# A change to a kernel

A Trainium2 kernel in Tile. Each change is traced through the code before it is run; then its result is given, and at the end why.

## The inputs

From the reference program:

~~~python
D_MODEL = 1024
BATCH = 1
SEQ = 2048
DEPTH = 1
CHUNK = 64
D_MIX = D_MODEL
D_ATT = D_MIX // 2
N_ATT_HEADS = 8
ATT_HEAD_DIM = D_ATT // N_ATT_HEADS
LEFT_CHUNKS = 8
BAND = (LEFT_CHUNKS + 1) * CHUNK
REL_CLIP = 128
D_GLA_V = D_MIX - D_ATT
N_GLA_HEADS = 4
D_GLA_K = D_GLA_V // 2
GLA_HEAD_K = D_GLA_K // N_GLA_HEADS
GLA_HEAD_V = D_GLA_V // N_GLA_HEADS
GLA_LOW_RANK = 16
GLA_TAU = 16.0
D_PLE = 256
LN_EPS = 1e-5
RMS_EPS = 1e-6
DEEPNORM_ALPHA = (2.0 * DEPTH) ** 0.25
DEEPNORM_BETA = (8.0 * DEPTH) ** -0.25
D_IN_PROJ = 4 * D_ATT + 2 * D_GLA_K + 2 * D_GLA_V + GLA_LOW_RANK
kernel_name = "hymba_chunked_attn_gla_deepnorm"
_first_inputs = setup_inputs
_narrow_inputs = setup_inputs
~~~

The reference program's inputs, by name, type and shape:

~~~text
x: float32 [1, 2048, 1024]
p: float32 [1, 1, 2048, 256]
ln_in_g: float32 [1024]
ln_in_b: float32 [1024]
w_in: float32 [1, 1024, 3600]
w_gla_gate: float32 [1, 16, 256]
b_gla_gate: float32 [1, 256]
rel_bias: float32 [1, 8, 257]
gla_norm_g: float32 [1, 4, 128]
w_out: float32 [1, 1024, 1024]
w_ple: float32 [1, 256, 1024]
w_ple_gate: float32 [1, 1024, 1024]
b_ple_gate: float32 [1, 1024]
ln_g: float32 [1, 1024]
ln_b: float32 [1, 1024]
~~~

## The kernel

This version passes the check below. Parts that the changes do not touch are left out, as marked.

~~~python
import heapq
from contextlib import ExitStack
import numpy as np
import concourse.bacc as bacc
import concourse.bass as bass
import concourse.tile as tile
from concourse import mybir
from concourse._compat import with_exitstack
from concourse.bass_utils import run_bass_kernel_spmd
import concourse._compat as _compat
def _quiet(msg, *args, **kwargs):
    kwargs.pop("level", None)
_compat.warn_once_per_call_stack = _quiet
_compat.log.warn_once_per_call_stack = _quiet
try:
    bass.log.warn_once_per_call_stack = _quiet
except Exception:
    pass
F32 = mybir.dt.float32
F32R = mybir.dt.float32r
I32 = mybir.dt.int32
AF = mybir.ActivationFunctionType
OP = mybir.AluOpType
AX = mybir.AxisListType
NEG = -1e30
ALPHA = 2.0 ** 0.25
NU = 61
DELAY = 1
NL = 2
LN_EPS = 1e-5
RMS_EPS = 1e-6
TAU_INV = 1.0 / 16.0
QSCALE = 0.125
@with_exitstack
def hymba_layer_kernel(
    ctx: ExitStack,
    tc: tile.TileContext,
    x: bass.AP,
    p: bass.AP,
    wi: bass.AP,
    wv: bass.AP,
    wo: bass.AP,
    wpg: bass.AP,
    wple: bass.AP,
    vec: bass.AP,
    lnrow: bass.AP,
    relr: bass.AP,
    wgate: bass.AP,
    out: bass.AP,
):
    nc = tc.nc
    seq = x.shape[0]
    NSB = seq // 1024
    base = ctx.enter_context(tc.tile_pool(name="base", bufs=1))
    pool_w = ctx.enter_context(tc.tile_pool(name="pool_w", bufs=8))
    pool_r = ctx.enter_context(tc.tile_pool(name="pool_r", bufs=2))
    pool_u = ctx.enter_context(tc.tile_pool(name="pool_u", bufs=NU))
    pool_p = ctx.enter_context(tc.tile_pool(name="pool_p", bufs=5))
    pool_t = ctx.enter_context(tc.tile_pool(name="pool_t", bufs=4))
    small = ctx.enter_context(tc.tile_pool(name="small", bufs=4))
    dram = ctx.enter_context(tc.tile_pool(name="dram", bufs=1, space=bass.MemoryType.DRAM))
    pproj = ctx.enter_context(tc.tile_pool(name="pproj", bufs=2, space=bass.MemoryType.PSUM))
    ptp = ctx.enter_context(tc.tile_pool(name="ptp", bufs=1, space=bass.MemoryType.PSUM))
    def U(name, dt=F32):
        return pool_u.tile([128, 512], dt, name=name, tag="u")
# ... lines 66 to 69 left out
    def defer(n, fn, heap=pend):
        clock["n"] += 1
        heapq.heappush(heap, (clock["t"] + n, clock["n"], fn))
    def run_pend(limit, heap=pend):
        while heap and heap[0][0] <= limit:
            heapq.heappop(heap)[2]()
    def step(sd):
        try:
            w = next(sd["gen"])
            sd["due"] += (1 if w is None else w) * sd["scale"]
            sd["done"] += 1
            if sd["done"] == sd["limit"]:
                sd["over"] = True
        except StopIteration:
            sd["over"] = True
    def tick():
        clock["t"] += 1
        run_pend(clock["t"])
        run_pend(clock["t"], lazy)
        for sd in list(sides):
            while not sd["over"] and sd["due"] <= clock["t"]:
                step(sd)
    def set_side(gen, scale=1.0, delay=0.0, limit=None, carry=False):
        sides.append({"gen": gen, "scale": scale, "due": clock["t"] + 1 + delay, "done": 0,
                      "limit": limit, "over": False, "carry": carry})
    def end_sides(every=False):
        for sd in list(sides):
            while not sd["over"] and (every or not sd["carry"]):
                step(sd)
        sides[:] = [sd for sd in sides if not sd["over"]]
    def end_pend():
        run_pend(1 << 60)
# ... lines 102 to 104 left out
    ident = base.tile([128, 128], F32, name="ident")
    anti = base.tile([128, 128], F32, name="anti")
    jp = U("jp", I32)[:, 0:128]
    nc.gpsimd.iota(jp, pattern=[[1, 128]], base=0, channel_multiplier=-1)
    nc.gpsimd.tensor_scalar(ident, jp, 0.0, None, op0=OP.is_equal)
    nc.vector.tensor_scalar(anti, jp, 0.0, None, op0=OP.is_lt)
    nc.vector.memset(anti[64:128, 0:64], 0.0)
    vecs = base.tile([128, 30], F32, name="vecs")
    nc.sync.dma_start(vecs, vec)
    lng, lnb = vecs[:, 0:8], vecs[:, 8:16]
    gnorm, bgate = vecs[:, 24:28], vecs[:, 28:30]
    hbpg = base.tile([128, 8], F32, name="hbpg")
    nc.vector.tensor_scalar(hbpg, vecs[:, 16:24], 0.5, None, op0=OP.mult)
    nhalf = base.tile([128, 8], F32, name="nhalf")
    nc.vector.memset(nhalf, -0.5)
    state = [[base.tile([128, 128], F32, name=f"st{s}_{i}") for i in range(2)] for s in range(2)]
    for s in range(2):
        nc.vector.memset(state[s][0], 0.0)
    wgt = base.tile([128, 256], F32R, name="wgt")
    def copy_split(src, hi, lo, lo_eng):
        nc.vector.tensor_copy(hi, src)
        lo_eng.tensor_tensor(lo, src, hi.bitcast(F32), op=OP.subtract)
    def rstd_of(var, eps, n):
        v1 = small.tile([128, 4], F32, name="v1")
        nc.vector.tensor_scalar(v1[:, :n], var, eps, None, op0=OP.add)
        r = small.tile([128, 4], F32, name="rstd")
        nc.gpsimd.tensor_tensor(r[:, :n], v1[:, :n], nhalf[:, :n], op=OP.pow)
        return r
    def x_load(sb, g, blocks=range(4)):
        xs = []
        for b in blocks:
            t0 = sb * 1024 + g * 512 + b * 128
            xs.append([U("x"), U("x")])
            for hf in range(2):
                nc.sync.dma_start(xs[-1][hf], x[t0:t0 + 128, hf * 512:(hf + 1) * 512])
        return xs
    def pair_stat(sts):
        mv = small.tile([128, 2, 2], F32, name="bmv2")
        for b, st in enumerate(sts):
            nc.vector.bn_aggr(mv[:, b, :], st)
        return mv, rstd_of(mv[:, :, 1], LN_EPS, 2)
    def pair_nm(mv, r):
        nm = small.tile([128, 2], F32, name="nmr2")
        nc.vector.scalar_tensor_tensor(nm, mv[:, :, 0], -1.0, r[:, 0:2], op0=OP.mult, op1=OP.mult)
        return nm
    def x_stat(xs, blocks):
        sts = []
        for b in blocks:
            st = small.tile([128, 2, 6], F32, name="bst")
            for i, h in enumerate(xs[b]):
                nc.vector.bn_stats(st[:, i, :], h)
            sts.append(st)
            yield
        mr = pair_stat(sts)
        yield
        nm = pair_nm(*mr)
        yield mr[1], nm
    def x_half(t, r, nm, b, eng):
        if eng is nc.scalar:
            nc.scalar.activation(t, t, AF.Identity, bias=nm[:, b:b + 1], scale=r[:, b:b + 1])
        else:
            eng.tensor_scalar(t, t, r[:, b:b + 1], nm[:, b:b + 1], op0=OP.mult, op1=OP.add)
    def x_norm(xs, on_act=False):
        for b in range(4):
            st = small.tile([128, 2, 6], F32, name="bst")
            for i, h in enumerate(xs[b]):
                nc.vector.bn_stats(st[:, i, :], h)
            mv = small.tile([128, 2], F32, name="bmv")
            nc.vector.bn_aggr(mv, st)
            r = rstd_of(mv[:, 1:2], LN_EPS, 1)
            yield
            if on_act:
                nm = small.tile([128, 1], F32, name="nmr")
                nc.vector.scalar_tensor_tensor(nm, mv[:, 0:1], -1.0, r[:, 0:1], op0=OP.mult, op1=OP.mult)
            for t in xs[b]:
                if on_act:
                    nc.scalar.activation(t, t, AF.Identity, bias=nm, scale=r[:, 0:1])
                else:
                    nc.vector.tensor_scalar(t, t, mv[:, 0:1], r[:, 0:1], op0=OP.subtract, op1=OP.mult)
            yield
    def ln_T(g, xs, pst, blocks=range(4)):
        c0 = blocks[0] * 128
        c = slice(c0, c0 + 128 * len(blocks))
        for k in range(8):
            ps = pst()
            for b in blocks:
                nc.tensor.transpose(ps[:, b * 128:(b + 1) * 128],
                                    xs[b][k // 4][:, (k % 4) * 128:(k % 4 + 1) * 128], ident)
            t = U("t")
            nc.scalar.activation(t[:, c], ps[:, c], AF.Identity, bias=lnb[:, k:k + 1], scale=lng[:, k:k + 1])
            if c0 == 0:
                hT_hi[k][g] = U("hh", F32R)
                hT_lo[k][g] = U("hl", F32R)
            copy_split(t[:, c], hT_hi[k][g][:, c], hT_lo[k][g][:, c],
                       nc.vector if k % 2 or len(blocks) < 4 else nc.gpsimd)
            yield
    order = []
    wt = {}
    def w_tile(pool, dt, i, name, tag="w"):
        n = order[i].shape[1] * order[i].shape[2]
        return pool.tile([128, 1088], dt, name=name, tag=tag)[:, 0:n].rearrange(
            "p (k c) -> p k c", c=order[i].shape[2])
    def w_load(i, pool=pool_r, tag="r"):
        if i >= len(order) or i in wt:
            return
        wt[i] = w_tile(pool, F32, i, "wraw", tag)
        nc.sync.dma_start(wt[i], order[i])
    def w_split(i, part=None):
        if i not in wt or isinstance(wt[i], tuple) and len(wt[i]) == 2:
            return
        if part != "lo":
            raw = wt[i]
            hi = w_tile(pool_w, F32R, i, "whi")
            if part == "act":
                nc.scalar.activation(hi, raw, AF.Copy)
            else:
                nc.vector.tensor_copy(hi, raw)
            wt[i] = (raw, hi, None)
        if part in (None, "lo"):
            raw, hi, _ = wt[i]
            lo = w_tile(pool_w, F32R, i, "wlo")
            nc.gpsimd.tensor_tensor(lo, raw, hi.bitcast(F32), op=OP.subtract)
            wt[i] = (hi, lo)
    def w_next(i):
        w_split(i)
        w_load(i + 2)
    def w_done(i):
        del wt[i]
        defer(DELAY, lambda: w_next(i + 4), lazy)
    def gemm(i, ks, c0, rhs, evac, last, cols=slice(0, 512), ps=None, lo_last=False):
        w_split(i)
        hi, lo = wt[i]
        if ps is None:
            ps = pproj.tile([128, 512], F32, name="proj")
        n = 3 * ks
        j = 0
        job = [[(k, hi, 0), (k, hi, 1), (k, lo, 0)] for k in range(ks)]
        if lo_last:
            job = [j[:2] for j in job] + [j[2:] for j in job]
# ... lines 244 to 251 left out
        if evac:
            defer(1, lambda: evac(ps))
    def h_rhs(g):
        return lambda k: (hT_hi[k][g], hT_lo[k][g])
    AQ, AK, AV, AG, GQ, GK, GV, GG = 0, 4, 8, 12, 16, 18, 20, 24
    for sb in range(NSB):
# ... lines 258 to 267 left out
    def take(n):
        c = cur[0]
        cur[0] += n
        return list(range(c, c + n))
    def load_rows():
        rows = []
        for i in range(2):
            for hf in range(2):
                t = pool_p.tile([128, 640], F32, name="rows", tag="p")
                nc.sync.dma_start(t[:, 0:512], bass.AP(
                    tensor=lnrow.tensor, offset=lnrow.offset + i * 1024 + hf * 512,
                    ap=[[0, 128], [1, 512]]))
                rows.append(t[:, 0:512])
        return rows
    def ln_store(sb, g, b, hf, y, rows, eng, mul=None):
        (mul or nc.vector).tensor_tensor(y, y, rows[hf], op=OP.mult)
        eng.tensor_tensor(y, y, rows[2 + hf], op=OP.add)
        ln_put(sb, g, b, hf, y)
    def ln_put(sb, g, b, hf, y):
        t0 = sb * 1024 + g * 512 + b * 128
        nc.sync.dma_start(out[t0:t0 + 128, hf * 512:(hf + 1) * 512], y)
    def ln_out(sb, g, rows, ys, pst):
        for b in range(4):
            st = small.tile([128, 2, 6], F32, name="bst")
            pss = []
            for hf in range(2):
                ps = pst()
                for k in range(4):
                    nc.tensor.transpose(ps[:, k * 128:(k + 1) * 128],
                                        ys[hf * 4 + k][:, b * 128:(b + 1) * 128], ident)
                nc.vector.bn_stats(st[:, hf, :], ps)
                pss.append(ps)
                yield
            mv = small.tile([128, 2], F32, name="bmv")
            nc.vector.bn_aggr(mv, st)
            nm = small.tile([128, 1], F32, name="nmu")
            nc.vector.tensor_scalar(nm, mv[:, 0:1], -1.0, None, op0=OP.mult)
            y = [U("ysb"), U("ysb")]
            for hf in range(2):
                nc.scalar.activation(y[hf], pss[hf], AF.Identity, bias=nm)
            r = rstd_of(mv[:, 1:2], LN_EPS, 1)
            yield
            yield
            for hf in range(2):
                nc.vector.scalar_tensor_tensor(y[hf], y[hf], r[:, 0:1], rows[hf],
                                               op0=OP.mult, op1=OP.mult)
                nc.gpsimd.tensor_tensor(y[hf], y[hf], rows[2 + hf], op=OP.add)
                ln_put(sb, g, b, hf, y[hf])
            yield
    def ln_last(sb, g, rows, ys, pst):
        st = [small.tile([128, 8, 6], F32, name="bst8") for _ in range(4)]
        y = [[U("ysb"), U("ysb")] for _ in range(4)]
        pss = {}
        def part(b, ks, ps):
            c = lambda k: slice(k % 4 * 128, k % 4 * 128 + 128)
            for k in ks:
                nc.tensor.transpose(ps[:, c(k)], ys[k][:, b * 128:(b + 1) * 128], ident)
            for k in ks:
                nc.vector.bn_stats(st[b][:, k, :], ps[:, c(k)])
        sc = {}
        def scale(b0):
            mv, r = pair_stat(st[b0:b0 + 2])
            nm = pair_nm(mv, r)
            for b in range(2):
                sc[b0 + b] = mv[:, b, 0:1], r[:, b:b + 1], nm[:, b:b + 1]
        def norm(b, hf):
            src = pss[b] if hf else y[b][0]
            nc.scalar.activation(y[b][hf], src, AF.Identity, bias=sc[b][2], scale=sc[b][1])
        def fin(b, hf, eng, mul=None):
            norm(b, hf)
            ln_store(sb, g, b, hf, y[b][hf], rows, eng, mul)
        def fin_v(b, hf):
            src = pss[b] if hf else y[b][0]
            t = y[b][hf]
            nc.vector.scalar_tensor_tensor(t, src, sc[b][0], rows[hf], op0=OP.subtract, op1=OP.mult)
            nc.vector.scalar_tensor_tensor(t, t, sc[b][1], rows[2 + hf], op0=OP.mult, op1=OP.add)
            ln_put(sb, g, b, hf, t)
        for b in range(4):
            ps = pst(0)
            part(b, range(4), ps)
            nc.scalar.activation(y[b][0], ps, AF.Copy)
            yield 3
        yield 2
        for b in range(2):
            pss[b] = pst(0)
            part(b, range(4, 6), pss[b])
            yield 1
        yield 9
        for b in range(2):
            part(b, range(6, 8), pss[b])
            yield 1.5
        scale(0)
        yield 3
        fin(0, 1, nc.gpsimd)
        fin(0, 0, nc.gpsimd)
        yield 1
        for b in range(2, 4):
            pss[b] = pst(b - 2)
            part(b, range(4, 6), pss[b])
        fin(1, 0, nc.gpsimd, nc.gpsimd)
        yield 3.5
        fin(1, 1, nc.gpsimd)
        yield 2
        yield 100
        for b in range(2, 4):
            part(b, [6], pss[b])
        for b in range(2, 4):
            part(b, [7], pss[b])
        scale(2)
        fin_v(2, 1)
        fin_v(3, 1)
        norm(3, 0)
        norm(2, 0)
        ln_store(sb, g, 2, 0, y[2][0], rows, nc.vector)
        ln_store(sb, g, 3, 0, y[3][0], rows, nc.gpsimd, nc.gpsimd)
    def silu_evac(ps, k, g, first):
        t = U("t")
        nc.scalar.activation(t, ps, AF.Tanh, scale=0.5)
        if first:
            mix[k][g] = U("mix")
            nc.vector.scalar_tensor_tensor(mix[k][g], t, 1.0, ps, op0=OP.add, op1=OP.mult)
        else:
            nc.vector.scalar_tensor_tensor(t, t, 1.0, ps, op0=OP.add, op1=OP.mult)
            nc.vector.scalar_tensor_tensor(mix[k][g], t, 0.5, mix[k][g], op0=OP.mult, op1=OP.mult)
    Fd = dram.tile([8, 128, 768], F32, name="relrows")
    khist = dram.tile([4, 2, 128, 512], F32, name="khist")
    vhist = dram.tile([2, 4, 2, 2, 128, 512], F32, name="vhist")
    def rel_load():
        ext = pool_t.tile([128, 6, 256], F32, name="ext", tag="t").rearrange("p a b -> p (a b)")[0:8, 0:768]
        nc.sync.dma_start(ext[:, 511:767], relr[:, 0:256])
        return ext
    def rel_rows(ext):
        nc.vector.memset(ext[:, 767:768], 0.0)
        nc.vector.tensor_copy(ext[:, 0:511], ext[:, 511:512].to_broadcast([8, 511]))
        nc.scalar.dma_start(Fd, ext[:, None, :].to_broadcast([8, 128, 768]))
    def gla_phase(sb):
        es = ExitStack()
        gps = es.enter_context(tc.tile_pool(name="glaps", bufs=1, space=bass.MemoryType.PSUM))
        glrT = [U("glrT", F32R), U("glrT", F32R)]
        for t in glrT:
            nc.gpsimd.memset(t.bitcast(F32), 0.0)
        antib = anti.bitcast(I32)[:, None, :].to_broadcast([128, 2, 128])
        att = []
        ps_tp = lambda: ptp.tile([128, 512], F32, name="tp")
        ps_kv = lambda: gps.tile([128, 512], F32, name="kvp")
        ins = {}
        def ev_q(u):
            def ev(ps):
                ins[u, "q"] = U("gq")
                nc.scalar.activation(ins[u, "q"], ps, AF.Copy, scale=QSCALE)
            return ev
        def ev_k(u):
            def ev(ps):
                ins[u, "k"] = U("gk")
                nc.scalar.activation(ins[u, "k"], ps, AF.Copy)
            return ev
        def gemm_v(i, u, b0, lo_last=False, last=False):
            g = u % 2
            w_split(i)
            w_split(i + 1)
            nw = max(256, order[i].shape[2])
            W = [wt[i + n] if nw > 256 else [t.rearrange("p (k a) c -> p k (a c)", a=2) for t in wt[i + n]]
# ... lines 430 to 435 left out
            for b in (b0, b0 + 1):
                if nw > 256 or b == b0:
                    ps = pproj.tile([128, 512], F32, name="proj")
                c0 = 0 if nw > 256 else b % 2 * 256
                job = [[(k, hT_hi, 0), (k, hT_lo, 0), (k, hT_hi, 1)] for k in range(8)]
                if lo_last:
# ... lines 442 to 449 left out
                if nw > 256:
                    defer(1, lambda ps=ps, b=b: ev_vg(ps, u, b))
            if last:
                w_done(i)
                w_done(i + 1)
            if nw == 256:
                v = ins[u, "v"][b0 // 2].rearrange("p b c -> p (b c)")
                defer(1, lambda: nc.scalar.activation(v, ps, AF.Copy))
        def ev_vg(ps, u, b):
            v, gl = ins[u, "v"][b // 2][:, b % 2, :], ins[u, "g"]
            nc.scalar.activation(v, ps[:, 0:256], AF.Copy)
            nc.scalar.activation(gl[:, b * 16:b * 16 + 16], ps[:, 256:272], AF.Copy)
            if b == 3:
                defer(3, lambda: ev_g(u % 2, gl))
        def ev_g(g, gl):
            p2 = ps_kv()
            for b in range(4):
                nc.tensor.transpose(p2[0:16, b * 128:(b + 1) * 128], gl[:, b * 16:b * 16 + 16], ident)
            hl = glrT[g]
            nc.scalar.activation(hl[0:16, :], p2[0:16, :], AF.Copy)
            nc.scalar.activation(hl[64:80, :], p2[0:16, :], AF.Copy)
            nc.vector.tensor_tensor(hl[32:48, :], p2[0:16, :], hl[0:16, :].bitcast(F32), op=OP.subtract)
        def state_split(s, i):
            for h in range(2):
                r, c = slice(64 * h, 64 * h + 64), slice(128 * h, 128 * h + 128)
                copy_split(state[s][i][r, :], sd[i][0][r, c], sd[i][1][r, c], nc.vector)
        def unit(s, g):
# ... lines 477 to 479 left out
            eL, en, L, qf, kf, kd, qp = (U(n) for n in ("eL", "en", "L", "qf", "kf", "kd", "qp"))
            b3 = lambda t: t.rearrange("p (b t) -> p b t", b=4)
            def heads(dst, e, eng):
                for h in range(2):
                    r = slice(64 * h, 64 * h + 64)
                    eng.tensor_tensor(dst[r, :, h, :], b3(q)[r], b3(e)[r], op=OP.mult)
            c8 = lambda t: t.rearrange("p (c t) -> p c t", t=64)
            c42 = lambda t: t.rearrange("p (b c t) -> p b c t", c=2, t=64)
            z = ps_kv()
            nc.tensor.matmul(z, lhsT=wgt[:, s * 128:(s + 1) * 128], rhs=glrT[g], start=True, stop=True)
            bg = bgate[:, s:s + 1]
            yield 1
            nc.scalar.activation(eL, z, AF.Abs, bias=bg)
            nc.scalar.activation(eL, eL, AF.Exp, scale=-1.0)
            vh = [U("gvh", F32R).rearrange("p (b c) -> p b c", c=256) for _ in range(2)]
            vl = [U("gvl", F32R).rearrange("p (b c) -> p b c", c=256) for _ in range(2)]
            for i in range(2):
                copy_split(v[i], vh[i], vl[i], nc.gpsimd)
            nc.vector.tensor_scalar(en, z, bg, 0.0, op0=OP.add, op1=OP.min)
            yield 2
            nc.scalar.activation(eL, eL, AF.Ln, bias=1.0)
            yield 2.2
            nc.vector.tensor_tensor(en, en, eL, op=OP.subtract)
            nc.vector.tensor_tensor_scan(L, mask, en, 0.0, OP.mult, OP.add)
            yield 1.5
            nc.scalar.activation(eL, L, AF.Exp, scale=TAU_INV)
            nc.scalar.activation(en, L, AF.Exp, scale=-TAU_INV)
            Le = c42(L)[:, :, :, 63]
            W = small.tile([128, 4, 2], F32, name="W")
            nc.vector.tensor_tensor(W[:, :, 0], Le[:, :, 0], Le[:, :, 1], op=OP.add)
            nc.vector.tensor_copy(W[:, :, 1], Le[:, :, 1])
            dA = small.tile([128, 4, 2], F32, name="dA")
            yield 1.2
            kn = pool_t.tile([128, 6, 256], F32, name="kn", tag="t").rearrange(
                "p a b -> p (a b)")[:, 0:768].rearrange("p (b a t) -> p b a t", b=4, a=3)
            nc.vector.tensor_tensor(c42(kd), W[:, :, :, None].to_broadcast([128, 4, 2, 64]), c42(L),
                                    op=OP.subtract)
            nc.vector.tensor_tensor(kn[:, :, 1, :], Le[:, :, 0:1].to_broadcast([128, 4, 64]),
                                    c42(L)[:, :, 0, :], op=OP.subtract)
            nc.scalar.activation(dA[:, :, 0], W[:, :, 0], AF.Exp, scale=TAU_INV)
            nc.scalar.activation(dA[:, :, 1], Le[:, :, 0], AF.Exp, scale=TAU_INV)
            heads(qd[0], eL, nc.vector)
            nc.gpsimd.tensor_tensor(qf, q, eL, op=OP.mult)
            yield 1.5
            nc.scalar.activation(kn[:, :, 1, :], kn[:, :, 1, :], AF.Exp, scale=TAU_INV)
            nc.scalar.activation(kd, kd, AF.Exp, scale=TAU_INV)
            nc.vector.tensor_tensor(kn[:, :, 0:3:2, :], c42(k), c42(en), op=OP.mult)
            heads(qd[1], en, nc.gpsimd)
            yield 1.5
            nc.vector.tensor_tensor(kn[:, :, 1, :], kn[:, :, 1, :], c42(k)[:, :, 0, :], op=OP.mult)
            nc.vector.tensor_tensor(kd, kd, k, op=OP.mult)
            nc.gpsimd.tensor_tensor(kf, k, eL, op=OP.mult)
            yield 1.5
            nc.vector.tensor_copy(c42(qp)[:, :, 0, :], c42(qf)[:, :, 0, :])
            nc.vector.tensor_tensor(c42(qp)[:, :, 1, :], c42(qf)[:, :, 1, :],
                                    dA[:, :, 1:2].to_broadcast([128, 4, 64]), op=OP.mult)
            qs = U("qsh", F32R), U("qsl", F32R)
            copy_split(qp, *qs, nc.gpsimd)
            if g == 0:
                state_split(s, 0)
# ... lines 540 to 543 left out
            nc.scalar.activation(kdT[0], p2, AF.Copy)
            nc.vector.tensor_tensor(kdT[1], p2, kdT[0].bitcast(F32), op=OP.subtract)
            yield 2
            def scores(bp):
                C, N = [gps.tile([128, 2, 2, 128], F32, name=f"CN{i}") for i in range(2)]
# ... lines 549 to 556 left out
                C = C.rearrange("p b a (h t) -> p b a h t", h=2)
                for h in range(2):
                    A = att[bp][:, h]
# ... lines 560 to 563 left out
            def mid(bp):
                for bb in range(2):
# ... lines 566 to 578 left out
                    for h in range(2):
                        r = slice(64 * h, 64 * h + 64)
                        nc.vector.scalar_tensor_tensor(sn[r, :], so[r, :], dA[r, b, 0:1],
                                                       kvp[r, h * 128:(h + 1) * 128], op0=OP.mult, op1=OP.add)
                    if g == 0 or b < 3:
                        state_split(s, (b + 1) % 2)
# ... lines 585 to 589 left out
            O = [gps.tile([128, 4, 128], F32, name=f"O{h}") for h in range(2)]
# ... lines 591 to 593 left out
        def tail(s, g, O):
# ... lines 595 to 599 left out
            for h in range(2):
                ss = small.tile([128, 4], F32, name="ss")
                nc.vector.tensor_reduce(ss, sq[h], axis=AX.X, op=OP.add)
                nc.vector.tensor_scalar(ss, ss, 1.0 / 128.0, None, op0=OP.mult)
                rs.append(rstd_of(ss, RMS_EPS, 4))
            yield 3
            for h in range(2):
# ... lines 607 to 609 left out
            for h in range(2):
                p2 = gps.tile([128, 4, 128], F32, name=f"O{h}").rearrange("p a b -> p (a b)")
# ... lines 612 to 620 left out
        def four(idx, s, g):
            u = 2 * s + g
            for b0 in (0, 2):
                gemm_v(idx[0], u, b0, last=(g == 1 and b0 == 2))
            gemm(idx[2], 8, 0, h_rhs(g), ev_q(u), g == 1)
            gemm(idx[3], 8, 0, h_rhs(g), ev_k(u), g == 1)
        def head(idx):
            names = ("O0", "O1", "tp")
            n = [0]
            def bank():
                n[0] += 1
                m = names[n[0] % 3]
                return ps_tp() if m == "tp" else gps.tile([128, 4, 128], F32, name=m).rearrange(
                    "p a b -> p (a b)")
            pss = [gps.tile([128, 4, 128], F32, name=f"CN{i}").rearrange("p a b -> p (a b)")
                    for i in range(2)]
            lo, hi = slice(0, 256), slice(256, 512)
            E = mybir.EngineType
            xs = edge["x0"]
            def side():
                yield from ln_T(0, xs, bank, range(2, 4))
                for b0 in (0, 2):
                    for v in x_stat(edge["x"], (b0, b0 + 1)):
                        pass
                    yield
                    for b in range(2):
                        for hf in range(2):
                            x_half(edge["x"][b0 + b][hf], *v, b, nc.scalar)
                    yield
                wgr = gate.pop()
                for r in (0, 32, 64):
                    r = slice(r, r + 16)
                    nc.vector.tensor_copy(wgt[r, :], wgr[r, :])
                nc.vector.tensor_tensor(wgt[r, :], wgr[r, :], wgt[r, :].bitcast(F32), op=OP.subtract)
                rel_rows(edge.pop("ext"))
                for _ in ln_T(1, edge["x"], bank):
                    yield 2
            with tc.manual_schedule(engines={E.DVE, E.Activation, E.Pool}):
                st = x_stat(xs, (0, 1))
                for _ in range(3):
                    next(st)
                w_split(0, "hi")
                v = next(st)
                w_split(0, "lo")
                for hf, b, eng in ((0, 0, nc.scalar), (0, 1, nc.vector), (1, 0, nc.vector), (1, 1, nc.scalar)):
                    x_half(xs[b][hf], *v, b, eng)
                w_split(1, "act")
                w_split(1, "lo")
                for _ in ln_T(0, xs, bank, range(0, 2)):
                    pass
                w_split(2, "act")
                w_split(2, "lo")
                for v in x_stat(xs, (2, 3)):
                    pass
                w_split(3, "act")
                for hf, b, eng in ((0, 0, nc.scalar), (0, 1, nc.vector), (1, 0, nc.vector), (1, 1, nc.scalar)):
                    x_half(xs[2 + b][hf], *v, b, eng)
                w_split(3, "lo")
                w_load(4)
                w_load(5)
                set_side(side(), delay=8, scale=0.9)
                gemm_v(idx[0], 0, 0, True)
                for m in (2, 3):
                    gemm(idx[m], 8, 0, h_rhs(0), None, False, lo, pss[m - 2], True)
                gemm_v(idx[0], 0, 2)
                for m in (2, 3):
                    gemm(idx[m], 8, 0, h_rhs(0), (ev_q, ev_k)[m - 2](0), False, hi, pss[m - 2])
                end_sides()
                end_pend()
        turn = [0]
        def ps_any():
            turn[0] += 1
            return gps.tile([128, 4, 128], F32, name=("CN0", "CN1", "O0", "O1")[turn[0] % 4]).rearrange(
                "p a b -> p (a b)")
        yield ps_any
        if sb:
            four(a, 0, 0)
        else:
            head(a)
        mask = U("smask")
        nc.gpsimd.memset(mask, 1.0)
        nc.gpsimd.memset(mask.rearrange("p (c t) -> p c t", t=64)[:, :, 0:1], 0.0)
        sd = []
        qd = []
        for i in range(2):
            t = pool_t.tile([128, 6, 256], F32, name="qd", tag="t").rearrange("p a b -> p (a b)")[:, 0:1024]
            nc.gpsimd.memset(t, 0.0)
            qd.append(t.rearrange("p (b h t) -> p b h t", b=4, h=2))
            t = U("sd", F32R)
            nc.gpsimd.memset(t.bitcast(F32), 0.0)
            sd.append((t[:, 0:256], t[:, 256:512]))
            t = U(f"att{i}")
            nc.gpsimd.memset(t, 0.0)
            att.append(t.rearrange("p (h b t) -> p h b t", h=2, b=2))
        end_sides()
# ... lines 716 to 729 left out
        for n in range(2):
            for g in range(2):
                gemm(gg[n], 8, 0, h_rhs(g),
                     lambda ps, n=n, g=g: silu_evac(ps, 4 + n, g, False), g == 1)
        end_sides()
        end_pend()
        def close():
            end_sides(True)
            es.close()
        edge["close"] = close
    def attn_phase(sb):
        es = ExitStack()
        aps = None
        Q = {}
        K = {}
        V = {}
        def ev_q(pr, g):
            def ev(ps):
                qh = [U("qh", F32R), U("qh", F32R)]
                ql = [U("ql", F32R), U("ql", F32R)]
                for h in range(2):
# ... lines 751 to 754 left out
                    for d in (h, 1 - h):
                        o = slice(64 * d, 64 * d + 64)
                        nc.vector.scalar_tensor_tensor(ql[h][o, :], ps[r, :], QSCALE,
                                                       qh[h][r, :].bitcast(F32),
                                                       op0=OP.mult, op1=OP.subtract)
                Q[pr, g] = qh, ql
            return ev
        def ev_k(pr, g):
            def ev(ps):
                for h in range(2):
                    K[pr, g, h] = t = U("k", F32R)
                    r = slice(64 * h, 64 * h + 64)
                    o = slice(64 - 64 * h, 128 - 64 * h)
                    nc.scalar.activation(t[r, :], ps[r, :], AF.Copy)
                    nc.vector.tensor_tensor(t[o, :], ps[r, :], t[r, :].bitcast(F32), op=OP.subtract)
                    if g == 1 and sb + 1 < NSB:
                        nc.sync.dma_start(khist[pr, h], t.bitcast(F32))
            return ev
        def gemm_v(i, pr, g, last):
            w_split(i)
            w_split(i + 1)
            W = [[t.rearrange("p (k a) c -> p k (a c)", a=2) for t in wt[i + n]] for n in range(2)]
            for bp in range(2):
                ps = pproj.tile([128, 512], F32, name="proj")
                for bb in range(2):
                    c = slice((2 * bp + bb) * 128, (2 * bp + bb) * 128 + 128)
                    for k in range(8):
# ... lines 782 to 785 left out
                        if k % 3 == 2 or k == 7:
                            tick()
                defer(1, lambda ps=ps, bp=bp: ev_v(ps, pr, g, bp))
            if last:
                w_done(i)
                w_done(i + 1)
        def ev_v(ps, pr, g, bp):
            p5 = ps.rearrange("p (b e h d) -> p b e h d", b=2, e=2, h=2)
            for e in range(2):
                t = U("v", F32R)
                t4 = t.rearrange("p (b h d) -> p b h d", b=2, h=2)
                nc.scalar.activation(t4[:, :, :, 0:64], p5[:, :, e], AF.Copy)
                nc.vector.tensor_tensor(t4[:, :, :, 64:128], p5[:, :, e],
                                        t4[:, :, :, 0:64].bitcast(F32), op=OP.subtract)
                if e == 0:
                    V[pr, g, bp] = t
                if e or g and sb + 1 < NSB:
                    nc.sync.dma_start(vhist[sb % 2, pr + e, g, bp], t.bitcast(F32))
        def v_load(pr, g, bp):
            V[pr, g, bp] = t = U("v", F32R)
            nc.sync.dma_start(t.bitcast(F32), vhist[(sb if g >= 0 else sb - 1) % 2, pr, g % 2, bp])
        def hist(pr, h):
            if sb == 0:
                return
            K[pr, -1, h] = t = U("k", F32R)
            nc.sync.dma_start(t.bitcast(F32), khist[pr, h])
            v_load(pr, -1, h)
        bias = {}
        def load_bias(pr, h):
            f = Fd[:]
            bias[pr, h] = t = pool_p.tile([128, 640], F32, name="bias", tag="p")
            nc.gpsimd.memset(t[64:128, 0:64], NEG)
            nc.gpsimd.memset(t[0:64, 576:640], NEG)
            for r0 in (0, 64):
                nc.sync.dma_start(t[r0:r0 + 64, r0:r0 + 576], bass.AP(
                    tensor=f.tensor, offset=f.offset + (2 * pr + h) * 128 * 768 + 127 + r0 * 768,
                    ap=[[767, 64], [1, 576]]))
        steps = [(pr, g, h, qp, a) for pr in range(4) for g in range(2) for h in range(2)
                 for qp in range(2) for a in range(2)]
        st = {}
        pts = {}
        pvs = {}
        att = {}
        def blk(n):
            pr, g, h, qp, a = steps[n]
            i = sb * 8 + g * 4 + 2 * qp + a
            return i, min(i, 4) + 1
        def S(n):
            pr, g, h, qp, a = steps[n]
# ... lines 835 to 838 left out
            ps = aps.tile([128, 1024], F32, name="S")
# ... lines 840 to 853 left out
            P = pool_p.tile([128, 640], F32, name="P", tag="p")
            s4 = small.tile([128, 4], F32, name="s4")
            nc.vector.tensor_tensor_reduce(P[:, :ncol], ps[:, 512 - n_prev:512 + n_cur],
                                           bias[pr, h][:, 640 - ncol:640], 1.0, -3e38,
                                           OP.add, OP.max, s4[:, 0:1])
            nc.vector.tensor_scalar(s4[:, 1:2], s4[:, 0:1], -1.0, None, op0=OP.mult)
            nc.scalar.activation(P[:, :ncol], P[:, :ncol], AF.Exp, bias=s4[:, 1:2], scale=1.0,
                                 accum_out=s4[:, 2:3])
            st[n] = (P, s4)
        def norm(n):
            ncol = blk(n)[1] * 128
            P, s4 = st[n]
            nc.vector.reciprocal(s4[:, 3:4], s4[:, 2:3])
            nc.gpsimd.tensor_scalar(P[:, :ncol], P[:, :ncol], s4[:, 3:4], 1.0,
                                    op0=OP.mult, op1=OP.mult)
        def T(n):
            a = steps[n][4]
            i, nkb = blk(n)
            P, _ = st.pop(n)
            if a == 0:
                pts[n // 2] = (pool_t.tile([128, 6, 256], F32R, name="PTh", tag="t"),
                               pool_t.tile([128, 6, 256], F32R, name="PTl", tag="t"))
# ... lines 876 to 879 left out
            for b0 in range(0, nkb, 3):
                nb = min(3, nkb - b0)
                ps = aps.tile([128, 3, 128], F32, name="PT", bufs=2)
# ... lines 883 to 886 left out
                nc.vector.tensor_tensor(Tl[:, ks, cs], ps[:, :nb, :], Th[:, ks, cs].bitcast(F32),
                                        op=OP.subtract)
        def PV(n):
            pr, g, h, qp, _ = steps[n]
            i, _ = blk(n - 1)
            Th, Tl = pts.pop(n // 2)
            if qp == 0:
                pvs[pr, g, h] = aps.tile([128, 512], F32, name="PV")
# ... lines 895 to 898 left out
            for m, (T_, b) in enumerate(jobs):
                c0 = 128 if b == i + 1 else 0
                c1 = 128 if b == i - 4 else 256
                gi, kb = b // 4 - 2 * sb, b % 4
                nc.tensor.matmul(pv[:, qp * 256 + c0:qp * 256 + c1],
                                 lhsT=V[pr, gi, kb // 2][:, kb % 2 * 256 + h * 128:kb % 2 * 256 + h * 128 + 128],
                                 rhs=T_[:, b - k0, c0:c1], start=(m == 0),
                                 stop=(m == len(jobs) - 1))
            if qp == 1:
                fold(pr, g, h)
        def fold(pr, g, h):
            pv = pvs.pop((pr, g, h))
            if h == 0:
                att[pr, g] = U("pvt")
            t = att[pr, g]
            r, o = slice(64 * h, 64 * h + 64), slice(64 - 64 * h, 128 - 64 * h)
            nc.scalar.activation(t[r, :], pv[o, :], AF.Copy)
            nc.vector.tensor_tensor(t[r, :], pv[r, :], t[r, :], op=OP.add)
            if h == 1:
                nc.vector.scalar_tensor_tensor(mix[pr][g], t, 0.5, mix[pr][g],
                                               op0=OP.mult, op1=OP.mult)
                del att[pr, g]
        def attn():
            N = len(steps)
            for n in range(N + 4):
                if 0 <= n - 1 < N:
                    norm(n - 1)
                if n < N:
                    pr, g, h, qp, a = steps[n]
                    if pr % 2 and n % 8 < 2:
                        v_load(pr, g, n % 8)
                    if g == 1 and qp == 1 and a == 1 and pr < 3:
                        S(n)
                        load_bias(pr + 1, h)
                        hist(pr + 1, h)
                    else:
                        S(n)
                yield
# ... lines 937 to 942 left out
        def gate(i, pr, g):
            gemm(i, 8, 0, h_rhs(g), lambda ps: silu_evac(ps, pr, g, True), g == 1)
        for pr in range(4):
            odd = pr % 2
            idx = take(4)
            for g in range(2):
# ... lines 949 to 952 left out
                elif odd and g == 0:
                    set_side(run, limit=16, delay=4, scale=0.85)
                else:
                    set_side(run, limit=16, delay=0.5, scale=0.97)
                if odd and g == 0:
# ... lines 958 to 968 left out
                if aps is None:
                    edge.pop("close")()
                    aps = es.enter_context(tc.tile_pool(name="attnps", bufs=1, space=bass.MemoryType.PSUM))
        gg = take(2)
        set_side(run, scale=0.7, delay=1)
        for g in range(2):
            for n in range(2):
                gemm(gg[n], 8, 0, h_rhs(g),
                     lambda ps, n=n, g=g: silu_evac(ps, 6 + n, g, False), g == 1)
                if n == 1 and g == 0:
                    set_side(mix_split(0), delay=2)
# ... lines 980 to 984 left out
    def mix_split(g):
        for k in (4, 5, 0, 1, 2, 3, 6, 7):
            mh[k][g] = U("mh", F32R)
            if g == 1 and k < 4:
                ml[k][g] = pool_p.tile([128, 640], F32R, name="mlp", tag="p")[:, 0:512]
            else:
                ml[k][g] = U("ml", F32R)
            copy_split(mix[k][g], mh[k][g], ml[k][g], nc.gpsimd if k % 2 else nc.vector)
            yield
    edge = {}
    def out_phase(sb):
        es = ExitStack()
        ops = es.enter_context(tc.tile_pool(name="outps", bufs=1, space=bass.MemoryType.PSUM))
        ps_tq = lambda: ops.tile([128, 512], F32, name="tq", bufs=3)
# ... lines 999 to 1001 left out
        def p_T(g):
            big = lambda name, dt: pool_t.tile([128, 6, 256], dt, name=name, tag="t")
# ... lines 1004 to 1007 left out
            yield
            flat = lambda t: t.rearrange("p a b -> p (a b)")[:, 0:1024]
            h_, l_ = flat(big("pTh", F32R)), flat(big("pTl", F32R))
            for k in range(2):
# ... lines 1012 to 1016 left out
                nc.scalar.activation(h_[:, c], ps, AF.Copy)
                nc.vector.tensor_tensor(l_[:, c], ps, h_[:, c].bitcast(F32), op=OP.subtract)
                pT[k] = (h_[:, c], l_[:, c])
                yield
        def ev_r(s, g):
            def ev(ps):
                t = U("t")
                nc.vector.scalar_tensor_tensor(t, hT_hi[s][g].bitcast(F32), ALPHA, ps,
                                               op0=OP.mult, op1=OP.add)
                nc.vector.scalar_tensor_tensor(t, hT_lo[s][g].bitcast(F32), ALPHA, t,
                                               op0=OP.mult, op1=OP.add)
                nc.scalar.activation(hT_hi[s][g], t, AF.Copy)
                nc.vector.tensor_tensor(hT_lo[s][g], t, hT_hi[s][g].bitcast(F32), op=OP.subtract)
            return ev
        def ev_ple(s):
            def ev(ps):
                ple[s] = U("ple")
                nc.scalar.activation(ple[s], ps, AF.Copy)
            return ev
        def r_sum(s, g):
            y = ys[g][s] = U("y")
            nc.gpsimd.tensor_tensor(y, hT_hi[s][g].bitcast(F32), hT_lo[s][g].bitcast(F32), op=OP.add)
        def ev_y(s, g, cols=slice(0, 512)):
            def ev(ps):
                t = U("t")[:, cols]
                nc.scalar.activation(t, ps[:, cols], AF.Tanh, scale=0.5, bias=hbpg[:, s:s + 1])
                nc.vector.scalar_tensor_tensor(t, t, 1.0, ple[s][:, cols], op0=OP.add, op1=OP.mult)
                if ys[g][s] is not None:
                    y = ys[g][s][:, cols]
                    nc.vector.scalar_tensor_tensor(y, t, 0.5, y, op0=OP.mult, op1=OP.add)
                    return
                y = ys[g][s] = U("y")
                nc.vector.scalar_tensor_tensor(y, t, 0.5, hT_hi[s][g].bitcast(F32),
                                               op0=OP.mult, op1=OP.add)
                nc.vector.tensor_tensor(y, y, hT_lo[s][g].bitcast(F32), op=OP.add)
# ... lines 1052 to 1055 left out
        set_side(p_T(0), scale=3)
# ... lines 1057 to 1065 left out
        for g in range(2):
# ... lines 1067 to 1071 left out
                def side():
                    yield from p_T(1)
                    if nxt:
                        yield from x_norm(xs, True)
                set_side(side(), scale=3)
            else:
                rows = load_rows()
                def side():
                    if nxt:
                        yield from ln_T(0, xs, ps_tq)
                        edge["x"] = x_load(sb + 1, 1)
                    yield from ln_out(sb, 0, rows, ys[0], ps_tq)
                    if nxt:
                        yield from x_norm(edge["x"], True)
                set_side(side(), scale=1.0 if nxt else 1.1)
                if not nxt:
                    bank = lambda n: ptp.tile([128, 512], F32, name="tp") if n else ps_tq()
# ... lines 1089 to 1096 left out
            def half(hf, s):
                c = slice(hf * 256, hf * 256 + 256)
                gemm(idx[s], 8, 0, h_rhs(g), ev_y(s, g, c), hf == 1, c)
            for j in last[:-NL]:
                half(*j)
            E = mybir.EngineType
# ... lines 1103 to 1124 left out
    for sb in range(NSB):
# ... lines 1126 to 1128 left out
            def side(ps_tp=ps_any):
                yield from ln_T(1, edge["x"], ps_tp)
                yield from ln_out(*edge["out"], ps_tp)
            set_side(side(), scale=0.8)
        for _ in gen:
# ... lines 1134 to 1136 left out
_INS = ["x", "p", "wi", "wv", "wo", "wpg", "wple", "vec", "lnrow", "relr", "wgate"]
# ... lines 1138 to 1140 left out
    def slabs(w):
        k, n = w.shape
        return c(w.reshape(k // 128, 128, n // 128, 128).transpose(2, 1, 0, 3))
# ... lines 1144 to 1164 left out
def build(ins, body):
    nc = bacc.Bacc("TRN2", target_bir_lowering=False, num_devices=1)
    args = [nc.dram_tensor(f"in_{n}_dram", ins[n].shape, mybir.dt.from_np(ins[n].dtype),
                           kind="ExternalInput").ap() for n in _INS]
    seq = ins["x"].shape[0]
    o = nc.dram_tensor("out_0_dram", (seq, 1024), F32, kind="ExternalOutput").ap()
    with tile.TileContext(nc) as tc:
        body(tc, *args, o)
    nc.finalize()
    return nc
def kernel(**inputs):
    ins = _layout(inputs)
    nc = build(ins, hymba_layer_kernel)
    r = run_bass_kernel_spmd(nc, [{f"in_{n}_dram": ins[n] for n in _INS}], core_ids=[0])
    return r.results[0]["out_0_dram"].reshape(1, -1, 1024)
~~~

## The check

Each version is built for the chip and then run in the instruction-level simulator with its race detector on. The run must end, and the outputs must be finite and agree with the reference within bounds. A version can fail by a data race, a semaphore race, a deadlock, NaN or inf, wrong values, a read of memory that it has not written, or a refusal by the build. The simulator fills memory that was never written with NaN and refuses most reads of bytes that still belong to an earlier tile. Tile gives a tile its slot at its first write; tiles of one tag take their slots in the order in which the code first writes them, while other ready work may be reordered; a deadlock over slots is found when the kernel is built.

## Change 1, to the kernel above

~~~diff
--- before.py
+++ after.py
@@ -26,7 +26,7 @@
 ALPHA = 2.0 ** 0.25
 NU = 61
 DELAY = 1
-NL = 2
+NL = 8
 LN_EPS = 1e-5
 RMS_EPS = 1e-6
 TAU_INV = 1.0 / 16.0
@@ -142,10 +142,10 @@
         mv = small.tile([128, 2, 2], F32, name="bmv2")
         for b, st in enumerate(sts):
             nc.vector.bn_aggr(mv[:, b, :], st)
-        return mv, rstd_of(mv[:, :, 1], LN_EPS, 2)
-    def pair_nm(mv, r):
+        return mv, rstd_of(mv[:, :len(sts), 1], LN_EPS, len(sts))
+    def pair_nm(mv, r, n=2):
         nm = small.tile([128, 2], F32, name="nmr2")
-        nc.vector.scalar_tensor_tensor(nm, mv[:, :, 0], -1.0, r[:, 0:2], op0=OP.mult, op1=OP.mult)
+        nc.vector.scalar_tensor_tensor(nm[:, :n], mv[:, :n, 0], -1.0, r[:, :n], op0=OP.mult, op1=OP.mult)
         return nm
     def x_stat(xs, blocks):
         sts = []
@@ -157,7 +157,7 @@
             yield
         mr = pair_stat(sts)
         yield
-        nm = pair_nm(*mr)
+        nm = pair_nm(*mr, len(sts))
         yield mr[1], nm
     def x_half(t, r, nm, b, eng):
         if eng is nc.scalar:
@@ -336,12 +336,6 @@
         def fin(b, hf, eng, mul=None):
             norm(b, hf)
             ln_store(sb, g, b, hf, y[b][hf], rows, eng, mul)
-        def fin_v(b, hf):
-            src = pss[b] if hf else y[b][0]
-            t = y[b][hf]
-            nc.vector.scalar_tensor_tensor(t, src, sc[b][0], rows[hf], op0=OP.subtract, op1=OP.mult)
-            nc.vector.scalar_tensor_tensor(t, t, sc[b][1], rows[2 + hf], op0=OP.mult, op1=OP.add)
-            ln_put(sb, g, b, hf, t)
         for b in range(4):
             ps = pst(0)
             part(b, range(4), ps)
@@ -366,20 +360,33 @@
             part(b, range(4, 6), pss[b])
         fin(1, 0, nc.gpsimd, nc.gpsimd)
         yield 3.5
-        fin(1, 1, nc.gpsimd)
-        yield 2
+        norm(1, 1)
         yield 100
+        TT = lambda eng, b, hf, i, op: eng.tensor_tensor(y[b][hf], y[b][hf], rows[2 * i + hf], op=op)
         for b in range(2, 4):
             part(b, [6], pss[b])
+        TT(nc.vector, 1, 1, 0, OP.mult)
         for b in range(2, 4):
             part(b, [7], pss[b])
-        scale(2)
-        fin_v(2, 1)
-        fin_v(3, 1)
-        norm(3, 0)
-        norm(2, 0)
-        ln_store(sb, g, 2, 0, y[2][0], rows, nc.vector)
-        ln_store(sb, g, 3, 0, y[3][0], rows, nc.gpsimd, nc.gpsimd)
+        mv, r = pair_stat(st[2:])
+        for b in range(2):
+            nc.vector.scalar_tensor_tensor(y[2 + b][1], pss[2 + b], mv[:, b, 0:1], rows[1],
+                                           op0=OP.subtract, op1=OP.mult)
+        nm = pair_nm(mv, r)
+        TT(nc.gpsimd, 1, 1, 1, OP.add)
+        ln_put(sb, g, 1, 1, y[1][1])
+        for b in (1, 0):
+            nc.scalar.activation(y[2 + b][0], y[2 + b][0], AF.Identity, bias=nm[:, b:b + 1], scale=r[:, b:b + 1])
+        for b in range(2):
+            nc.vector.scalar_tensor_tensor(y[2 + b][1], y[2 + b][1], r[:, b:b + 1], rows[3],
+                                           op0=OP.mult, op1=OP.add)
+            ln_put(sb, g, 2 + b, 1, y[2 + b][1])
+        TT(nc.gpsimd, 3, 0, 0, OP.mult)
+        TT(nc.vector, 2, 0, 0, OP.mult)
+        TT(nc.vector, 2, 0, 1, OP.add)
+        ln_put(sb, g, 2, 0, y[2][0])
+        TT(nc.vector, 3, 0, 1, OP.add)
+        ln_put(sb, g, 3, 0, y[3][0])
     def silu_evac(ps, k, g, first):
         t = U("t")
         nc.scalar.activation(t, ps, AF.Tanh, scale=0.5)
@@ -656,14 +663,18 @@
                 for _ in ln_T(1, edge["x"], bank):
                     yield 2
             with tc.manual_schedule(engines={E.DVE, E.Activation, E.Pool}):
-                st = x_stat(xs, (0, 1))
-                for _ in range(3):
-                    next(st)
-                w_split(0, "hi")
-                v = next(st)
-                w_split(0, "lo")
-                for hf, b, eng in ((0, 0, nc.scalar), (0, 1, nc.vector), (1, 0, nc.vector), (1, 1, nc.scalar)):
-                    x_half(xs[b][hf], *v, b, eng)
+                st = [x_stat(xs, (b,)) for b in range(2)]
+                for _ in range(2):
+                    next(st[0])
+                next(st[1])
+                r, nm = next(st[0])
+                next(st[1])
+                x_half(xs[0][0], r, nm, 0, nc.scalar)
+                x_half(xs[0][1], r, nm, 0, nc.vector)
+                r, nm = next(st[1])
+                x_half(xs[1][0], r, nm, 0, nc.scalar)
+                x_half(xs[1][1], r, nm, 0, nc.vector)
+                w_split(0)
                 w_split(1, "act")
                 w_split(1, "lo")
                 for _ in ln_T(0, xs, bank, range(0, 2)):
~~~

### Trace

1. The hunks, in the diff's order.
 - `NL = 2` becomes `8`; the printed use is `for j in last[:-NL]`. It sets how many halves leave that loop.
 - `pair_stat` and `pair_nm` take a block count: tags `bmv2`, `v1`, `rstd`, `nmr2` (pool `small`, 4 slots each).
 - `x_stat` passes `len(sts)` on.
 - `fin_v` is removed from `ln_last`.
 - The end of `ln_last` is rewritten: tiles `y[1][1]`, `y[2][*]`, `y[3][*]`, PSUM `pss[1..3]`, `rows[0..3]`, the yields, seven puts in a new order.
 - In `head`, the statistics of blocks 0 and 1 are split into two generators, and `w_split(0)` moves behind the halves.

2. `NL`. The lines that build `last` and those that issue the remaining halves (1089 to 1096, 1103 to 1124) are in the partly omitted `out_phase`, so how the remainder is issued is not visible. The printed lines show only that `half` is called for all but the last eight entries. Does this alone break a value? Each `half(hf, s)` runs `gemm(..., c)` with columns 0:256 or 256:512, and `ev_y` writes `ys[g][s][:, cols]`. The result does not depend on which loop calls it, as long as every entry is called once. If the rest is taken as `last[-NL:]`, the split stays complete. A longer hand-ordered stretch fixes engine order to program order, and program order cannot by itself form a cycle of data waits between producers and consumers; here only a slot that a later instruction frees could close one. Nothing printed turns this into a fault; it stays a residual risk.

3. `pair_stat` with one block. `mv` is `[128, 2, 2]`; `bn_aggr(mv[:, 0, :], st)` writes columns 0 and 1 of row 0. Row 1 is never written, so is it read? `mv[:, :1, 1]` is `[128, 1]`, and `rstd_of(..., 1)` uses `v1[:, :1]`, `nhalf[:, :1]`, `r[:, :1]`. `pair_nm(mv, r, 1)` reads `mv[:, :1, 0]` and `r[:, :1]` and writes `nm[:, :1]`. No unwritten byte is read. With two blocks the slices are `:2`, equal to the old ones. `ln_last` calls `pair_nm(mv, r)` with default 2 and two blocks, consistent.

4. The generators in `head`. A one-block `x_stat` yields after `bn_stats` (first), after `pair_stat` (second), and the pair `(r, nm)` (third). By hand: `next(st[0])` twice gives the statistics and `pair_stat` of block 0; `next(st[1])` gives the statistics of block 1; `r, nm = next(st[0])` is the third yield, a two-tuple; `next(st[1])` is `pair_stat` of block 1; `r, nm = next(st[1])` is its third. No `None` is unpacked.

5. Does `x_half` use the right column? All four calls for blocks 0 and 1 pass `b = 0`, so they read `r[:, 0:1]` and `nm[:, 0:1]`. Block 1 has its own `r, nm`, also in column 0. The data tiles are `xs[0][0..1]`, then `xs[1][0..1]`; each half is normalised once. The names `st`, `r`, `nm` are locals of `head`; `side()` binds its own `r` and `v`, so no closure picks up a changed name. The later `for v in x_stat(xs, (2, 3))` binds `v` anew and does not need the deleted assignment.

6. Slots and order in `head`. Statistics there take `bmv2`, `rstd`, `nmr2` three times before the side starts, below four slots. On VectorE the order is: stats 0, aggregate 0, add; stats 1; `nm` 0 (waits for GpSimd `pow` 0); aggregate 1, add; half of block 0; `nm` 1 (waits for `pow` 1). GpSimd has `pow` 0, `pow` 1, then the low part of weight 0. Each wait points backwards in the text, so in-order queues form no cycle.

7. `w_split(0)`. With `part=None` it writes `hi` by VectorE, sets the 3-tuple, then unpacks it and writes `lo` by GpSimd, leaving `(hi, lo)`. In `head` the tag `w` is still first written as hi 0, lo 0, hi 1, lo 1, and so on. `gemm_v(idx[0], ...)` later finds a 2-tuple. Nothing is lost.

8. `ln_last`, block 1 half 1. The old `fin(1, 1, ...)` did norm, multiply by `rows[1]`, add `rows[3]`, put. Now `norm(1, 1)` writes `y[1][1]` from `pss[1]` with `sc[1]`, set by `scale(0)`. After `yield 100`, `TT(nc.vector, 1, 1, 0, OP.mult)` indexes `rows[2*0+1] = rows[1]`, `TT(nc.gpsimd, 1, 1, 1, OP.add)` indexes `rows[3]`, then comes `ln_put`. The three accesses cross engines, but each goes through the tile `y[1][1]`, which Tile tracks.

9. PSUM banks. `tq` has three slots: `pss[0]`, `pss[1]`, `pss[2]` come from it, and `pss[3]` is `pst(1)`; the `bank` lambda gives it the `tp` tile. `norm(1, 1)` still precedes the wait, so `pss[1]` is released no later in the text. The transposes into chunks 6 and 7 of `pss[2]` and `pss[3]` share banks with the `bn_stats` reads; the same tile carries both, and Tile serialises same-bank pairs. The new vector multiply between them touches only SBUF.

10. Blocks 2 and 3, half 1. First `(pss - mean) * rows[1]`, then `* r + rows[3]`: the LayerNorm of half 1. In the first instruction only `pss[2 + b]` is in PSUM; `rows[1]` and the scalar `mv[:, b, 0:1]` are in SBUF. The Trainium skill's PSUM page allows a VectorE instruction one tensor input from PSUM, so the operand form is legal. `y[2 + b][1]` gets its first write here, before its read. All operands start at partition 0, so the quadrant hazard has no input.

11. Blocks 2 and 3, half 0. `y[2][0]` and `y[3][0]` hold the raw transposes from `nc.scalar.activation(y[b][0], ps, AF.Copy)`. The activation with `bias=nm`, `scale=r` gives `r*y - mean*r`. `for b in (1, 0)` covers both, with column `b`. Then `y[3][0]` is multiplied by `rows[0]` on GpSimd and `y[2][0]` on VectorE; each gets `rows[2]` by VectorE and is put. GpSimd sees no PSUM operand in either call.

12. Is any half stored twice or missed? Early: (0,1), (0,0), (1,0). Late: (1,1), (2,1), (3,1), (2,0), (3,0). That is eight distinct puts. No `sc[2]` or `sc[3]` reader remains, and `fin_v` has no caller left in `ln_last`.

13. Could the part behind `yield 100` start too soon, now that `yield 2` is gone? It starts two scaled ticks earlier if it expires by the clock. The yields up to there, 12 + 2 + 2 + 9 + 3 + 3 + 1 + 3.5, are 35.5, followed by 100. The total tick count is in omitted lines. The long yield is evidently ended by draining the sides; only a margin of at most two ticks in 135 could matter.

14. Weighing. The riskiest new access is the unwritten second row of `mv` in the one-block path, closed by `mv[:, :len(sts), 1]` and `mv[:, :n, 0]`. The rewritten tail repeats the same arithmetic in another order, on tracked tiles and legal operands. What remains is the unseen use of `NL`. The forecast is a pass.

Verdict before the run: it passes the check (chance of passing: 88 in 100).

### Result

The version passed the check.

## Why change 1 passed

A near version read memory that it had not written, or went out of bounds:

~~~text
RuntimeError: Attempt to read data for sbuf tensor bmv2_168 (id: 42) accessed memory that's partially uninitialized
~~~

From that version to this one:

~~~diff
--- before.py
+++ after.py
@@ -144,7 +144,7 @@
             nc.vector.bn_aggr(mv[:, b, :], st)
         return mv, rstd_of(mv[:, :len(sts), 1], LN_EPS, len(sts))
-    def pair_nm(mv, r):
+    def pair_nm(mv, r, n=2):
         nm = small.tile([128, 2], F32, name="nmr2")
-        nc.vector.scalar_tensor_tensor(nm, mv[:, :, 0], -1.0, r[:, 0:2], op0=OP.mult, op1=OP.mult)
+        nc.vector.scalar_tensor_tensor(nm[:, :n], mv[:, :n, 0], -1.0, r[:, :n], op0=OP.mult, op1=OP.mult)
         return nm
     def x_stat(xs, blocks):
@@ -158,5 +158,5 @@
         mr = pair_stat(sts)
         yield
-        nm = pair_nm(*mr)
+        nm = pair_nm(*mr, len(sts))
         yield mr[1], nm
     def x_half(t, r, nm, b, eng):
~~~

The weak place is the one-block path. `st = [x_stat(xs, (b,)) for b in range(2)]` makes `pair_stat` run once per block, so `nc.vector.bn_aggr(mv[:, b, :], st)` fills only `mv[:, 0, :]` of a `[128, 2, 2]` tile. The second row stays unwritten, and column 1 of `rstd` with it.

Two kinds of line keep the reads inside what was written. `rstd_of(mv[:, :len(sts), 1], LN_EPS, len(sts))` bounds the variance read, and `nm[:, :n], mv[:, :n, 0], -1.0, r[:, :n]` bounds the mean and scale reads, with `n` supplied by `pair_nm(*mr, len(sts))`. Both `x_half` groups then use column 0 only.

The near version had the first bound but not the second. Its `pair_nm` still read `mv[:, :, 0]` and `r[:, 0:2]`, and the message names `bmv2`, the tile of `mv`, as partially uninitialized.

The deciding rule comes from the check's statement and the message: a VectorE read of bytes never written is refused. The kernel before the change kept the wide slices safely because every caller gave two blocks: `x_stat` with pairs, and `scale` with `st[b0:b0 + 2]`. `ln_last` still passes two, `st[2:]`, and uses the default `n=2`.

On a chip. No chip run of this version is shown, and a pass in the simulator leaves that open.

The trace in hindsight. The forecast was right. Step 3 decided it: it found the unwritten row of `mv` and the slices that avoid it, which the near version's message confirms.

Step 1 is false in "seven puts in a new order": the rewritten end of `ln_last` issues five puts, for (1,1), (2,1), (3,1), (2,0) and (3,0), as step 12 lists.

Step 2 rested on left-out lines of `out_phase`. Step 13 guessed that the long yield is "evidently ended by draining the sides". The run settles in the simulator that `NL = 8` and the dropped `yield 2` break nothing there.

To carry over. When a helper written for two blocks is called with one, check that every read in every function it feeds, the mean as well as the variance, is cut to the rows actually written.
